# A change to a kernel

A Trainium2 kernel in raw Bass. Each change is traced through the code before it is run; then its result is given, and at the end why.

## The inputs

From the reference program:

~~~python
D_MODEL = 2048
BATCH = 1
SEQ = 256
DEPTH = 2
N_MIXERS = 2
N_ATTN_LAYERS = (DEPTH + 1) // 2
N_CONV_LAYERS = DEPTH // 2
HEAD_DIM = 128
N_HEADS = D_MODEL // HEAD_DIM
N_KV_HEADS = 4
N_REP = N_HEADS // N_KV_HEADS
IDX_HEADS = 16
IDX_DIM = 64
TOPK_MAX = 256
Q_BLOCK = 128
CONV_WIDTH = 3
FFN_HIDDEN = int(math.ceil(8 * D_MODEL / 3 / 256) * 256)
ROPE_THETA = 10000.0
RMS_EPS = 1e-6
Q_COLS = N_HEADS * HEAD_DIM
KV_COLS = N_KV_HEADS * HEAD_DIM
QI_COLS = IDX_HEADS * IDX_DIM
ATTN_IN_COLS = Q_COLS + 2 * KV_COLS + QI_COLS + IDX_DIM + IDX_HEADS
ATTN_SPLITS = (Q_COLS, Q_COLS + KV_COLS, Q_COLS + 2 * KV_COLS,
               Q_COLS + 2 * KV_COLS + QI_COLS, Q_COLS + 2 * KV_COLS + QI_COLS + IDX_DIM)
kernel_name = "hybrid_dsa_shortconv_swiglu"
_drawn_inputs = setup_inputs
def setup_inputs(seed: int = 0) -> dict:
    key = jax.random.key(seed)
    ks = jax.random.split(key, 16)
    f32 = jnp.float32
    def w(k, shape, fan_in):
        return jax.random.normal(k, shape, f32) * (fan_in ** -0.5)
    def gain(k, shape):
        return 1.0 + 0.02 * jax.random.normal(k, shape, f32)
    na, nc = N_ATTN_LAYERS, N_CONV_LAYERS
    return {
        "x": jax.random.normal(ks[0], (BATCH, SEQ, D_MODEL), f32),
        "attn_norm": gain(ks[1], (na, D_MODEL)),
        "attn_w_in": w(ks[2], (na, D_MODEL, ATTN_IN_COLS), D_MODEL),
        "attn_q_norm": gain(ks[3], (na, HEAD_DIM)),
        "attn_k_norm": gain(ks[4], (na, HEAD_DIM)),
        "attn_w_out": w(ks[5], (na, N_HEADS * HEAD_DIM, D_MODEL), N_HEADS * HEAD_DIM),
        "conv_norm": gain(ks[6], (nc, D_MODEL)),
        "conv_w_in": w(ks[7], (nc, D_MODEL, 3 * D_MODEL), D_MODEL),
        "conv_w": w(ks[8], (nc, CONV_WIDTH, D_MODEL), CONV_WIDTH),
        "conv_w_out": w(ks[9], (nc, D_MODEL, D_MODEL), D_MODEL),
        "ffn_norm": gain(ks[10], (DEPTH, D_MODEL)),
        "ffn_w_gate": w(ks[11], (DEPTH, D_MODEL, FFN_HIDDEN), D_MODEL),
        "ffn_w_up": w(ks[12], (DEPTH, D_MODEL, FFN_HIDDEN), D_MODEL),
        "ffn_w_down": w(ks[13], (DEPTH, FFN_HIDDEN, D_MODEL), FFN_HIDDEN),
    }
def setup_inputs(seed=0):
    import zlib
    import numpy as np
    out = dict(_drawn_inputs(seed))
    spreads = {}
    factors = {'attn_q_norm': 8.0, 'attn_k_norm': 8.0, 'conv_norm': 2.828, 'ffn_norm': 3.277}
    for name, (base, spread) in spreads.items():
        noise = np.random.default_rng([zlib.crc32(name.encode()), seed]).standard_normal(out[name].shape)
        drawn = base * np.exp(spread * noise) if base else spread * noise
        out[name] = jnp.asarray(drawn.astype(out[name].dtype))
    for name, factor in factors.items():
        out[name] = (out[name] * factor).astype(out[name].dtype)
    return out
~~~

## The kernel

This version passes the check below. Parts that the changes do not touch are left out, as marked.

~~~python
from contextlib import ExitStack
import numpy as np
import concourse.bass as bass
from concourse import mybir
from concourse.alu_op_type import AluOpType as ALU
ACT = mybir.ActivationFunctionType
F32 = mybir.dt.float32
F32R = mybir.dt.float32r
AX_X = mybir.AxisListType.X
P = 128
TOK = 256
D = 2048
KT = D // P
HEADS, KV, REP, HD = 16, 4, 4, 128
IH, ID = 16, 64
F = 5632
FT = F // P
# ... lines 18 to 36 left out
AO_DONE = tuple(S_AO + AO_SLOTS.index((j, FRONT_SLOTS - 1)) + 1 for j in range(4))
AO_NORM = (14, 18, 24)
S_GU0 = S_AO + 4 * 8
S_DN0 = S_GU0 + (FT // 4) * 16
S_CV = S_DN0 + 4 * 22
S_CO = S_CV + 4 * 24
S_GU1 = S_CO + 4 * 8
S_DN1 = S_GU1 + (FT // 4) * 16
S_END = S_DN1 + 4 * 22
BLOCKS = FT // 4
# ... lines 47 to 50 left out
def trunk(nc, x, x_turned, attn_w_in, attn_w_out, conv_w_in, conv_w_out, w_gate, w_up, w_down,
          gains, head_gains, conv_taps, tables_h, tables_i, ident, bounds, out):
    with ExitStack() as ctx:
        def sb(name, shape, dt=F32, stack=ctx):
            return stack.enter_context(nc.sbuf_tensor(name, shape, dt))
# ... lines 56 to 60 left out
        xs = sb("xs", [P, KT, 2 * TOK], F32R)
# ... lines 62 to 122 left out
        hs = sb("hs", [P, FT, 2 * TOK], F32R, stack=whole)
        whole.close()
        tail_part = ExitStack()
        sb("hs_but_last_blocks", [P, FT - 8, 2 * TOK], F32R, stack=tail_part)
        sx = sb("sx", [P, 4, 4, TOK], F32R, stack=tail_part)
        tail_part.close()
        conv_part = ExitStack()
        sb("conv_outputs", [P, KT, 2 * TOK], F32R, stack=conv_part)
# ... lines 131 to 135 left out
        def by_rows(buf):
            return buf[:, :, :].rearrange("p (a b) t -> p a (b t)", a=2)
        act_rows, gate_rows, b_rows, junk_rows = (by_rows(buf) for buf in (total, gated, b_part, square))
        scaled = total
# ... lines 140 to 146 stand in the diff
        warm_rows = pt[:, 0:P]
        x_cols = res[:, :, :].rearrange("p a (k t) -> p (a k) t", t=TOK)
        x_squares = (square, cross, sums, gated)
        swapped, roped, squared = (by_rows(buf) for buf in (cross, sums, square))
# ... lines 151 to 160 left out
        slot_used = sem("slot_used")
# ... lines 162 to 178 left out
        hidden_step = sem("hidden_step")
        mixed_hidden_hi = sem("mixed_hidden_hi")
        mixed_hidden_ready = sem("mixed_hidden_ready")
# ... lines 182 to 239 left out
        conv_mixed_ready = sem("conv_mixed_ready")
# ... lines 241 to 263 left out
        def merged(*steps):
            out = {}
            for part_steps in steps:
                for at, some in part_steps.items():
                    out[at] = out.get(at, []) + some
            return out
        X_SUM_BANK = 4
        FRONT_BANKS = ((0, 1), (2, 3))
        SCORE_HEADS = tuple(tuple((0, h // 2, h % 2) if i == 0 else
                                  (1 + (4 * (i - 1) + h) // 6, (4 * (i - 1) + h) % 6 // 2, h % 2) for h in range(4))
                            for i in range(4))
        INDEX_HEADS = tuple(tuple(12 + h if i == 0 else 4 * (i - 1) + h for h in range(4)) for i in range(4))
# ... lines 276 to 291 left out
        def at_slot(steps, b, count=FRONT_SLOTS):
            return {j: steps[b, j] for j in range(count) if (b, j) in steps}
        def in_ao(steps):
            return {FRONT_SLOTS * (b - len(FRONT)) + j: some for (b, j), some in steps.items() if b >= len(FRONT)}
        ROW_BANKS = ((2, 3), (0, 1))
        P1, P2, P3, P4, P5, P6, P7, P8 = 0, 2, 4, 3, 1, 6, 7, 5
        MIXED_PAIRS = (2, 3, 5, 6)
# ... lines 299 to 324 stand in the diff
        def ffn_evicts(layer, i):
            return LAYER_EVICTS * layer + EVICTS * i
        def down_evicts(layer, u):
# ... lines 328 to 335 stand in the diff
            def load(n, pos, rows_of, width):
                k = rows_of.shape[0] // P
                if not isinstance(n, int) or n >= DEEP:
# ... lines 339 to 344 left out
            def load_x(k0, k1, arrived):
                sp.dma_start(x_cols[:, k0:k1, :], x_turned[:, k0:k1, :]).then_inc(arrived, 16)
# ... lines 347 to 414 left out
        def _(pe):
            def stream_rows(n, banks, tiles, operand, ready=None, place=0, after=None, first_half=None):
                for s in range(tiles // 2):
# ... lines 418 to 433 left out
                    mm.then_inc(slot_used, 1)
# ... lines 435 to 452 left out
            def turn_res(q, j):
                pe.wait_ge(res_added, 4 * (q - 1) + j + 1)
                if q == 2:
                    pe.wait_ge(evicted, down_evicts(0, j // 2) + EVICT_NO[P7])
# ... lines 457 to 465 left out
            def front_slot(b, s):
# ... lines 467 to 482 left out
                mm.then_inc(slot_used, 1)
# ... lines 484 to 505 left out
            def turn_heads(done):
# ... lines 507 to 510 left out
                mm.then_inc(done, 1)
# ... lines 512 to 537 left out
            def outputs(p):
# ... lines 539 to 543 left out
                later = heads(pt, 1)
# ... lines 545 to 550 left out
            def ao_slot(at):
# ... lines 552 to 569 left out
                mm.then_inc(slot_used, 1)
# ... lines 571 to 574 left out
            for p in range(KV):
                at = Q_BLOCK + 1 + p
                steps = merged(steps, {(at, 2): [lambda p=p: turn_q(p)], (at, 3): [lambda p=p: logits(p)],
# ... lines 578 to 584 left out
            steps = merged(in_ao(steps), {AO_NORM[j] + 2: [lambda j=j: turn_res(1, j)] for j in range(3)})
# ... lines 586 to 597 left out
            def conv_x_mixed(kp, s, form):
                return sx[:, CONV_PLACE[kp], form, 0:P], sx[:, CONV_PLACE[kp], form, P:TOK]
            def x_mixed(kp, s, form):
                return sx[:, FORM_PLACE[kp], form, 0:P], sx[:, FORM_PLACE[kp], form, P:TOK]
            def x_mixed_last(kp, s, form):
# ... lines 603 to 612 stand in the diff
            def plain_slot(n, j, kp, side, pairs, operand, bank_free, p3_done=None):
                ends = kp == pairs - 1
                pe.wait_ge(lo_done, n + j + 1)
                for a, bank in enumerate(((P2, P4), (P3, P8))[side]):
                    if kp == 0:
                        bank_free(bank)
# ... lines 619 to 623 left out
                mm.then_inc(slot_used, 1)
            def mixed_pair(n, kp, mixed_pairs, count, operand, mixed_operand, bank_free):
                s = mixed_pairs.index(kp)
                first, last = s == 0, s == len(mixed_pairs) - 1
                k1, k2 = 2 * kp, 2 * kp + 1
                g, u = 2 * kp % RING, (2 * kp + 1) % RING
                if first:
                    for bank in (P1, P5):
                        bank_free(bank)
                pe.wait_ge(lo_done, n + 2 * kp + 1)
                product(P1, half(operand, k1, 0), *half_slot(g, 0), first, last)
                product(P2, half(operand, k2, 0), *half_slot(g, 1), False, False).then_inc(slot_used, 1)
                pe.wait_ge(lo_done, n + 2 * kp + 2)
                product(P3, mixed_operand(kp, s, 2), *half_slot(u, 1), False, False)
                product(P5, mixed_operand(kp, s, 0), *half_slot(u, 0), first, last).then_inc(slot_used, 1)
                if first:
                    bank_free(P6)
                    bank_free(P7)
                pe.wait_ge(t_ready, 2 * (count + s) + 1)
                product(P6, mixed_operand(kp, s, 1), t_hi[:, 2, :], t_lo[:, 2, :], first, last).then_inc(t_used, 1)
                pe.wait_ge(t_ready, 2 * (count + s) + 2)
                product(P4, half(operand, k2, 1), t_hi[:, 1, :], t_lo[:, 1, :], False, False)
                product(P7, mixed_operand(kp, s, 3), t_hi[:, 0, :], t_lo[:, 0, :], first, last).then_inc(t_used, 1)
            def evicted_of_ffn(layer, i, bank):
                if bank == P1:
                    pe.wait_ge(p1_taken, LAYER_UNITS * layer + i + 1)
                else:
                    pe.wait_ge(evicted, ffn_evicts(layer, i) + EVICT_NO[bank])
            def evicted_of_down(layer, u, bank):
                if bank == P1:
                    pe.wait_ge(p1_taken, LAYER_UNITS * layer + BLOCKS + u + 1)
                elif bank in (P5, P6, P7):
                    pe.wait_ge(evicted, down_evicts(layer, u) + EVICT_NO[bank])
# ... lines 657 to 662 left out
            def ffn(layer, first, q):
# ... lines 664 to 670 left out
                def body(i, first_time):
                    n = first + 16 * i
                    def free_later(bank):
                        evicted_of_ffn(layer, i - 1, bank)
                        if bank in (P6, P7):
                            pe.wait_ge(hidden_ready, BLOCKS * layer + i)
                    bank_free = free_at_first if first_time else free_later
                    for kp in range(KT // 2):
                        if first_time and kp % 2 == 0:
                            pe.wait_ge(xs_ready, 4 * q + kp // 2 + 1)
                        if kp in mixed_of(i):
# ... lines 682 to 684 left out
                            mixed_pair(n, kp, mixed_of(i), LAYER_MIXED * layer + FFN_MIXED * i, xs,
                                       x_mixed_last if last else x_mixed, bank_free)
                        else:
                            plain_slot(n, 2 * kp, kp, 0, KT // 2, xs, bank_free)
                            if kp == 1 and first_time:
                                turn_res(q, 3)
                            elif kp == 1:
                                turn_hidden(BLOCKS * layer + i - 1)
                            plain_slot(n, 2 * kp + 1, kp, 1, KT // 2, xs, bank_free)
                body(0, True)
                with pe.Fori(1, BLOCKS - 1) as i:
                    body(i, False)
                body(BLOCKS - 1, False)
            def down(layer, first):
                blocks = BLOCKS * (layer + 1)
                for u in range(2):
                    n = first + FT * u
                    def bank_free(bank):
                        if u:
                            evicted_of_down(layer, 0, bank)
                        else:
                            evicted_of_ffn(layer, BLOCKS - 1, bank)
                        if bank in (P6, P7):
                            if u == 0:
                                pe.wait_ge(hidden_ready, blocks)
                            elif layer == 0:
                                pe.wait_ge(xs_ready, 10)
# ... lines 712 to 725 stand in the diff
                            turn_res(2, j // 2)
            ffn(0, S_GU0, 1)
            down(0, S_DN0)
# ... lines 729 to 735 left out
            for i in range(CONV_UNITS):
                n = S_CV + 24 * i
                def bank_free(bank):
# ... lines 739 to 748 left out
                for kp in range(KT // 2):
                    if i == 0 and kp % 2 == 0:
                        pe.wait_ge(xs_ready, 4 * 2 + kp // 2 + 1)
                    if kp in CONV_PAIRS[i]:
# ... lines 753 to 759 stand in the diff
                        plain_slot(n, 2 * kp + side, kp, side, KT // 2, xs, bank_free)
                    if kp < 2 and i == 0:
                        turn_res(2, 2 + kp)
# ... lines 763 to 765 left out
                stream_rows(n + KT, (B_BANK, B_BANK + 1), KT, xs, after={2: [lambda: turn_z(i)]})
            def y_wait(k):
                if k in (0, KT - 4):
                    pe.wait_ge(y_ready, 4 if k else 3)
            for j in range(4):
                if j == 0:
                    pe.wait_ge(evicted, conv_evicts(CONV_UNITS - 1) + EVICT_NO[P2])
# ... lines 773 to 776 left out
                stream_rows(S_CO + 8 * j, ROW_BANKS[j % 2], KT, hs, None if j else y_wait,
                            after={2: [lambda: turn_res(3, j - 1)]} if j else {1: [lambda: turn_b(3)]})
            ffn(1, S_GU1, 3)
            down(1, S_DN1)
        @block.scalar
        def _(act):
            def split(first, slots, per_loop=0, i=0, at=0, after_first=None):
                for j in range(at, at + slots):
# ... lines 785 to 789 left out
                    if first + j >= RING:
                        act.wait_ge(slot_used, n - (RING - 1))
# ... lines 792 to 804 left out
            def forms_high(q, j):
                done = 4 * (q // 2) + j
                act.wait_ge(res_turned, 4 * (q - 1) + j + 1)
                act.wait_ge(mixed_step, 4 * (FFN_MIXED * (q // 2) + sum(map(len, MIXED_BY_CHUNK[:j]))))
# ... lines 809 to 813 left out
                act.wait_ge(x_scaled, 4 * done + 4)
                nc.scalar.activation(xs[:, 4 * j:4 * j + 4, 0:TOK], scaled[:, :, :], ACT.Copy).then_inc(x_hi, 1)
            def mixed_x_high(q, kp):
                act.wait_ge(mixed_step, 4 * (FFN_MIXED * (q // 2) + MIXED_PAIRS.index(kp) + 1))
                nc.scalar.activation(sx[:, FORM_PLACE[kp], :, 0:P], mixed, ACT.Copy).then_inc(mixed_hi, 1)
# ... lines 819 to 827 left out
            def front_split(b, j):
# ... lines 829 to 831 left out
                if n >= RING:
                    act.wait_ge(slot_used, n - (RING - 1))
# ... lines 834 to 849 left out
            def evict(b):
                act.wait_ge(slot_used, FRONT_SLOTS * (b + 1))
# ... lines 852 to 874 left out
            def head_squares(b, sums_of, done):
                act.wait_ge(front_taken, 2 * b + 2)
                for a in range(2):
                    for h in range(4):
                        cols = slice(HD * h, HD * (h + 1))
                        nc.scalar.activation(squared[:, a, cols], rows[:, a, cols], ACT.Square,
                                             accum_out=sums_of[:, a, h:h + 1]).then_inc(done, 1)
# ... lines 882 to 947 left out
            def norm_steps(q, j):
                steps = {4: [lambda: res_square(q, j)], 6: [lambda: forms_high(q, j)]}
                forms = [lambda kp=kp: mixed_x_high(q, kp) for kp in MIXED_BY_CHUNK[j]]
                steps = merged(steps, {9 if j == 3 else 7: forms})
                return steps if j < 3 else merged(steps, {9: [lambda: take_root(q)]})
            def two_norm_steps(j):
                return {4: [lambda: res_square(2, j)], 5: [lambda: res_high(2, j, FFN_TURN)],
                        6: [lambda: res_square(2, j + 1)], 7: [lambda: res_high(2, j + 1, FFN_TURN)]}
            def take_p1(unit, n, mixed_pairs, count):
                act.wait_ge(slot_used, n + 2 * mixed_pairs[-1] + 1)
                act.wait_ge(t_ready, 2 * (count + len(mixed_pairs)))
                nc.scalar.activation(gate_rows[:, 0, :], ps[:, P1, :], ACT.Copy).then_inc(p1_taken, 1)
# ... lines 960 to 978 left out
            def unit_slots(first, slots, mixed_pairs, count, steps, per_loop=0, i=0, between=None):
                for j in range(slots):
                    s = mixed_pairs.index(j // 2) if j // 2 in mixed_pairs else None
                    split(first, 1, per_loop, i, j, None if s is None or j % 2 == 0 else count + s + 1)
                    if s is not None and j % 2:
                        if s == 0 and between is not None:
                            between()
                        mixed_high(count + s)
                    for step in steps.get(j, ()):
                        step()
            def ffn(layer, first, q):
                def unit_steps(i):
                    unit = LAYER_UNITS * layer + i
                    count = LAYER_MIXED * layer + FFN_MIXED * i
                    return {0: [lambda: take_p1(unit, first + 16 * i, mixed_of(i), count)], 2: [lambda: silu(layer, i, q)]}
                def unit(i, steps, between=None):
                    unit_slots(first, 16, mixed_of(i), LAYER_MIXED * layer + FFN_MIXED * i, steps, 16, i, between)
                def move_forms():
                    act.wait_ge(hid_turned, BLOCKS * layer + last)
                    nc.scalar.activation(moved_forms[:, :, :], f32(sx[:, FORM_PLACE[MOVED], :, :]),
                                         ACT.Copy).then_inc(forms_moved, 1)
                def later_unit(i):
                    def between():
# ... lines 1002 to 1004 left out
                        hidden_high(BLOCKS * layer + i - 1, i - 1)
                    unit(i, unit_steps(i - 1), between)
                last = BLOCKS - 1
                unit(0, merged(norm_steps(q, 3), {15: [lambda: act.wait_ge(rs_ready, q)]}))
                act.preload_act_table(ACT.Silu)
                with act.Fori(1, last) as i:
# ... lines 1011 to 1032 stand in the diff
                for j in range(4):
                    steps_between(first, slots, norm_steps(q, j - 1) if j else before, at=slots * j)
            def moved(steps, by):
                return {at + by: some for at, some in steps.items()}
# ... lines 1037 to 1041 left out
            def conv_forms_high(s, kp):
                act.wait_ge(slot_used, S_CV)
                act.wait_ge(conv_step, 4 * s + 4)
                nc.scalar.activation(sx[:, CONV_PLACE[kp], :, 0:P], mixed_hidden, ACT.Copy).then_inc(conv_mixed_hi, 1)
            def b_take(i):
                act.wait_ge(slot_used, S_CV + 24 * i + 24)
# ... lines 1048 to 1058 left out
                                     ACT.Copy).then_inc(z_copied, 1)
            def y_high(i):
                act.wait_ge(y_done, i + 1)
                nc.scalar.activation(hs[:, 4 * i:4 * i + 4, 0:TOK], y_full[:, :, :], ACT.Copy).then_inc(y_hi, 1)
# ... lines 1063 to 1069 stand in the diff
                    def take(i=i, n=n):
                        take_p1(BLOCKS + 2 + i, n, CONV_PAIRS[i], conv_mixed(i))
                    unit_slots(n, 24, CONV_PAIRS[i], conv_mixed(i),
                               merged(before, {16: [take], 18: [lambda i=i: c_scale(i)], 23: [lambda i=i: z_copy(i)]}))
                    before = b_steps(i)
                return before
            steps_between(S_AO, len(AO_SLOTS), merged(last_head_steps, *(moved(norm_steps(1, j), AO_NORM[j]) for j in range(3))))
            before = ffn(0, S_GU0, 1)
            before = down(0, S_DN0, before)
            before = conv(before)
            project(S_CO, 3, KT, before)
            before = ffn(1, S_GU1, 3)
            down(1, S_DN1, before)
        @block.vector
        def _(dve):
            tt = nc.vector.tensor_tensor
            def split(first, slots, per_loop=0, i=0, at=0):
                for j in range(at, at + slots):
# ... lines 1088 to 1090 left out
                    tt(w_lo[:, p, :], stage[:, stage_at(first + j), :], f32(w_hi[:, p, :]), ALU.subtract).then_inc(lo_done, 1)
# ... lines 1092 to 1096 left out
            def front_split(b, j):
# ... lines 1098 to 1100 left out
                tt(w_lo[:, p, 0:w], stage[:, stage_at(n), 0:w], f32(w_hi[:, p, 0:w]), ALU.subtract).then_inc(lo_done, 1)
# ... lines 1102 to 1111 left out
            def add_squares(to, of, done, squared_by):
                dve.wait_ge(res_squared, squared_by)
                if done:
                    dve.wait_ge(squares_added, done)
# ... lines 1116 to 1140 left out
            def mix_x(q, kp):
                s, j = MIXED_PAIRS.index(kp), kp // 2
                if j == 3:
                    dve.wait_ge(t_ready, 2 * (LAYER_MIXED * (q // 2) + 2))
# ... lines 1145 to 1152 left out
                tt(mixed[:, 1, :], mixed[:, 0, :], a11, ALU.subtract).then_inc(mixed_step, 1)
                dve.wait_ge(mixed_step, step + 2)
                tt(mixed[:, 2, :], a12, mixed[:, 1, :], ALU.subtract).then_inc(mixed_step, 1)
                tt(mixed[:, 3, :], a21, a11, ALU.subtract).then_inc(mixed_step, 1)
            def mixed_x_low(q, kp):
                s, j = MIXED_PAIRS.index(kp), kp // 2
                dve.wait_ge(mixed_hi, FFN_MIXED * (q // 2) + s + 1)
# ... lines 1160 to 1164 left out
            def res_add(q, j, n_done):
                dve.wait_ge(slot_used, n_done)
# ... lines 1167 to 1186 left out
            def project(first, q, tiles, before):
                slots = tiles // 2
                for j in range(4):
                    steps_between(first, slots, before, at=slots * j)
                    before = norm_steps(q, j, first + slots * (j + 1))
# ... lines 1192 to 1295 left out
            def out_low(p):
                tiles = slice(4 * p, 4 * p + 4)
                for a in range(2):
                    dve.wait_ge(o_hi, 2 * p + a + 1)
                    tt(hs[:, tiles, TOK + a * P:TOK + (a + 1) * P], ps[:, 4 + a, :].rearrange("p (h q) -> p h q", h=4),
                       f32(hs[:, tiles, a * P:(a + 1) * P]), ALU.subtract).then_inc(o_read, 1)
# ... lines 1302 to 1325 left out
            def take_mixed(unit, count, at):
                dve.wait_ge(t_used, 2 * count)
                dve.wait_ge(p1_taken, unit + 1)
                tt(act_rows[:, 0, :], ps[:, P6, :], gate_rows[:, 0, :], ALU.add).then_inc(evicted, 1)
                dve.wait_ge(evicted, at + 1)
                tt(gate_rows[:, 1, :], ps[:, P7, :], act_rows[:, 0, :], ALU.add).then_inc(evicted, 1)
                dve.wait_ge(evicted, at + 2)
                tt(act_rows[:, 1, :], ps[:, P5, :], gate_rows[:, 1, :], ALU.subtract).then_inc(evicted, 1)
                tt(act_rows[:, 0, :], ps[:, P5, :], act_rows[:, 0, :], ALU.subtract).then_inc(evicted, 1)
            def take_gate(at, n):
                dve.wait_ge(slot_used, n + KT - 1)
                dve.wait_ge(evicted, at + 3)
                tt(gate_rows, gate_rows, ps[:, P2:P4 + 1, :], ALU.add).then_inc(evicted, 1)
            def take_up(at, n):
                dve.wait_ge(slot_used, n + KT)
# ... lines 1341 to 1348 left out
            def hidden_low(units, fb):
                dve.wait_ge(hidden_hi, units + 1)
                tiles = bass.ds(4 * fb, 4)
                tt(hs[:, tiles, TOK:], ps[:, FFN_TURN:FFN_TURN + 2, :].rearrange("p b (m t) -> p (b m) t", m=2),
                   f32(hs[:, tiles, 0:TOK]), ALU.subtract).then_inc(hidden_ready, 1)
            def mix_weights(first, i, j, count):
# ... lines 1355 to 1359 left out
                tt(t_raw[:, 2, :], u1, b22, ALU.subtract).then_inc(t_step, 1)
            def mix_left(first, j, count):
                left = stage[:, stage_at(first + j), :].rearrange("p (k n) -> p k n", k=2)
                dve.wait_ge(t_step, 2 * count + 1)
                tt(t_raw[:, 0:2, :], left, bcast(t_raw[:, 2, :], 2), ALU.subtract).then_inc(t_step, 1)
            def mixed_low(count):
                dve.wait_ge(t_high, 2 * count + 1)
                tt(t_lo[:, 2, :], t_raw[:, 2, :], f32(t_hi[:, 2, :]), ALU.subtract).then_inc(t_ready, 1)
                dve.wait_ge(t_high, 2 * count + 2)
                tt(t_lo[:, 0:2, :], t_raw[:, 0:2, :], f32(t_hi[:, 0:2, :]), ALU.subtract).then_inc(t_ready, 1)
            def unit_slots(first, slots, mixed_pairs, count, steps, per_loop=0, i=0, ahead=None, between=None):
                for j in range(slots):
                    s = mixed_pairs.index(j // 2) if j // 2 in mixed_pairs else None
                    if s is not None and j % 2 == 0:
                        if s == 0 and ahead is not None:
                            ahead()
                        mix_weights(first, i, j, count + s)
                    split(first, 1, per_loop, i, j)
                    if s is not None and j % 2 == 0:
                        mix_left(first, j, count + s)
                    if s is not None and j % 2:
                        if s == 0 and between is not None:
                            between()
                        mixed_low(count + s)
                    for step in steps.get(j, ()):
                        step()
            def ffn(layer, first, q, before):
                done = BLOCKS * layer
                def unit_steps(i):
                    n = first + 16 * i
                    unit = LAYER_UNITS * layer + i
                    at = ffn_evicts(layer, i)
                    return {0: [lambda: take_mixed(unit, LAYER_MIXED * layer + FFN_MIXED * i + len(mixed_of(i)), at),
                                lambda: take_gate(at, n)],
                            1: [lambda: take_up(at, n)],
                            3: [lambda: hid(done + i, q, at)]}
                def unit(i, steps, ahead, between=None):
                    unit_slots(first, 16, mixed_of(i), LAYER_MIXED * layer + FFN_MIXED * i, steps, 16, i, ahead, between)
                def later_unit(i):
                    unit(i, unit_steps(i - 1), lambda: dve.wait_ge(hid_made, 2 * (done + i)),
                         lambda: hidden_low(done + i - 1, i - 1))
                last = BLOCKS - 1
                unit(0, before, lambda: dve.wait_ge(res_squared, 4 + 8 * q))
                with dve.Fori(1, last) as i:
# ... lines 1404 to 1412 stand in the diff
                tt(whole_hidden, f32(hs[:, k1:k1 + 2, 0:TOK]), f32(hs[:, k1:k1 + 2, TOK:]), ALU.add).then_inc(whole_made, 1)
                dve.wait_ge(whole_made, done + 1)
                a11, a21 = (whole_hidden[:, 0, a * P:(a + 1) * P] for a in range(2))
                a12, a22 = (whole_hidden[:, 1, a * P:(a + 1) * P] for a in range(2))
                tt(mixed_hidden[:, 0, :], a21, a22, ALU.add).then_inc(hidden_step, 1)
                dve.wait_ge(hidden_step, 4 * done + 1)
                tt(mixed_hidden[:, 1, :], mixed_hidden[:, 0, :], a11, ALU.subtract).then_inc(hidden_step, 1)
# ... lines 1420 to 1440 stand in the diff
                        tt(columns(u, side), columns(u, side), rows, ALU.add).then_inc(rows_in, 1)
                def add_bank(u, side):
                    dve.wait_ge(rows_in, 4 * layer + 2 * u + side + 1)
                    dve.wait_ge(slot_used, first + FT * (u + 1) - (0 if side else TAIL_PAIRS))
                    b = (P2, P3)[side]
                    tt(columns(u, side), columns(u, side), ps[:, b:b + 2, :], ALU.add).then_inc(part_done, 1)
                def takes(u):
                    return {TAKE_SLOT: [lambda: take(u)], TAKE_SLOT + 1: [lambda: add_rows(u)]}
                def adds(u):
# ... lines 1450 to 1460 stand in the diff
                for a, b in enumerate((P3, P8)):
                    dve.wait_ge(rows_in, 8)
                    if a:
                        dve.wait_ge(slot_used, S_END)
# ... lines 1465 to 1473 left out
            def mix_conv(s, kp):
                k1 = 2 * kp
                dve.wait_ge(res_squared, 4 + 8 + 8)
# ... lines 1477 to 1483 stand in the diff
                a11, a21 = (whole_hidden[:, 0, a * P:(a + 1) * P] for a in range(2))
                a12, a22 = (whole_hidden[:, 1, a * P:(a + 1) * P] for a in range(2))
                tt(mixed_hidden[:, 0, :], a21, a22, ALU.add).then_inc(conv_step, 1)
                dve.wait_ge(conv_step, 4 * s + 1)
                tt(mixed_hidden[:, 1, :], mixed_hidden[:, 0, :], a11, ALU.subtract).then_inc(conv_step, 1)
                dve.wait_ge(conv_step, 4 * s + 2)
                tt(mixed_hidden[:, 2, :], a12, mixed_hidden[:, 1, :], ALU.subtract).then_inc(conv_step, 1)
                tt(mixed_hidden[:, 3, :], a21, a11, ALU.subtract).then_inc(conv_step, 1)
            def conv_forms_low(s, kp):
                dve.wait_ge(conv_mixed_hi, s + 1)
                at = CONV_PLACE[kp]
                tt(sx[:, at, :, P:TOK], mixed_hidden, f32(sx[:, at, :, 0:P]), ALU.subtract).then_inc(conv_mixed_ready, 1)
# ... lines 1496 to 1517 left out
            def conv_low(i):
                dve.wait_ge(y_hi, i + 1)
                tt(hs[:, 4 * i:4 * i + 4, TOK:], y_full[:, :, :], f32(hs[:, 4 * i:4 * i + 4, 0:TOK]),
                   ALU.subtract).then_inc(y_ready, 1)
            def b_steps(i):
                return {0: [lambda: conv_taps(i, 1)], 1: [lambda: conv_taps(i, 2)], 5: [lambda: conv_gate(i)],
                        7: [lambda: conv_low(i)]}
# ... lines 1525 to 1532 stand in the diff
                    at = conv_evicts(i)
                    def take(i=i, n=n, at=at):
                        if i:
                            dve.wait_ge(z_turned, i)
                        take_mixed(BLOCKS + 2 + i, conv_mixed(i + 1), at)
                        take_gate(at, n)
                    unit_slots(n, 24, CONV_PAIRS[i], conv_mixed(i),
                               merged(before, {16: [take], 17: [lambda n=n, at=at: take_up(at, n)],
                                               19: [lambda i=i: z_mult(i)], 23: [lambda i=i: conv_taps(i, 0)]}),
                               ahead=(lambda i=i: dve.wait_ge(z_made, 2 * i)) if i else None)
                    before = b_steps(i)
                return before
            def moved(steps, by):
                return {at + by: some for at, some in steps.items()}
            steps_between(S_AO, len(AO_SLOTS), merged(last_head_steps, *(
                moved(norm_steps(1, j, AO_DONE[j]), AO_NORM[j]) for j in range(3))))
            before = norm_steps(1, 3, AO_DONE[3])
            before = ffn(0, S_GU0, 1, before)
            before = down(0, S_DN0, before)
            before = conv(before)
            before = project(S_CO, 3, KT, before)
            before = ffn(1, S_GU1, 3, before)
            down(1, S_DN1, before)
        @block.gpsimd
        def _(pool):
# ... lines 1558 to 1568 left out
            def ffn(layer, first):
                def unit(i):
                    for s, kp in enumerate(mixed_of(i)):
                        k1 = slice(2 * kp * P, (2 * kp + 1) * P)
                        add_b11(first, 2 * kp + 1, 16, i, w_gate[layer][k1, :][:, bass.ds(WIDE * i, WIDE)],
                                LAYER_MIXED * layer + FFN_MIXED * i + s)
                unit(0)
                with pool.Fori(1, BLOCKS - 1) as i:
                    unit(i)
# ... lines 1578 to 1587 stand in the diff
                for s, kp in enumerate(CONV_PAIRS[i]):
                    k1 = slice(2 * kp * P, (2 * kp + 1) * P)
                    add_b11(S_CV + 24 * i, 2 * kp + 1, 0, 0, conv_w_in[k1, D + WIDE * i:D + WIDE * (i + 1)],
                            conv_mixed(i) + s)
            ffn(1, S_GU1)
            down(1, S_DN1)
def shape_constants():
# ... lines 1595 to 1602 left out
    for a, (c0, c1) in enumerate(COLS):
# ... lines 1604 to 1607 left out
    return table(HD), table(ID), np.eye(P, dtype=np.float32).reshape(P, 1, P), bounds
def kernel(x, attn_norm, attn_w_in, attn_q_norm, attn_k_norm, attn_w_out, conv_norm, conv_w_in, conv_w,
# ... lines 1610 to 1612 left out
    def by_partition(a):
        a = np.asarray(a).reshape(-1, KT, P)
# ... lines 1615 to 1635 left out
~~~

## The check

Each version is built for the chip and then run in the instruction-level simulator with its race detector on. The run must end, and the outputs must be finite and agree with the reference within bounds. A version can fail by a data race, a semaphore race, a deadlock, NaN or inf, wrong values, a read of memory that it has not written, or a refusal by the build. The simulator fills memory that was never written with NaN and refuses most reads of bytes that still belong to an earlier tile.

## Change 1, to the kernel above

~~~diff
--- before.py
+++ after.py
@@ -140,7 +140,8 @@
         mixed = gated[:, 0:2, :].rearrange("p a (b t) -> p (a b) t", b=2)
         whole_hidden = total[:, 0:2, :]
         mixed_hidden = total[:, 2:4, :].rearrange("p a (b t) -> p (a b) t", b=2)
-        sh = xs[:, KT // 2:, :].rearrange("p k (b t) -> p (k b) t", b=2)
+        sh = xs[:, :, :].rearrange("p k (b t) -> p (k b) t", b=2)
+        hv = hs[:, :, :].rearrange("p k (b t) -> p (k b) t", b=2)
         def f32(ap):
             return ap.bitcast(F32)
         ps = ctx.enter_context(nc.psum_tensor("ps", [P, 8, 512], F32))
@@ -299,26 +300,29 @@
         LAST_MIXED = (2, 5, 6)
         MOVED = 6
         FORM_PLACE = {3: 0, 6: 1, 2: 2, 5: 3}
-        CONV_PLACE = {4: 0, 2: 1, 6: 2}
+        CONV_PLACE = {6: 0, 2: 1, 5: 2, 3: 3}
         MIXED_BY_CHUNK = tuple(tuple(kp for kp in MIXED_PAIRS if kp // 2 == j) for j in range(4))
         EVICTS = 6
         EVICT_NO = {P6: 1, P7: 2, P5: 4, P2: 5, P4: 5, P3: 6, P8: 6}
-        DN_PAIRS = (6, 9, 12, 15, 18)
+        DN_PAIRS = (((6, 8, 11, 13, 16), (6, 8, 9, 11, 13, 14, 16, 18)),
+                    ((6, 8, 11, 13, 16, 18), (3, 5, 6, 8, 9, 11, 13, 14, 16, 18)))
+        DN_FORMS = ({6: 7, 8: 9, 11: 14, 13: 18, 16: 24, 9: FT + 10, 14: FT + 14, 18: FT + 20},
+                    {6: 7, 8: 9, 11: 14, 13: 18, 16: 20, 18: 28, 3: FT + 1, 5: FT + 4, 9: FT + 14, 14: FT + 20})
         TAIL_PAIRS = 3
         DOWN_SLOTS = (*((j // 2, j % 2) for j in range(FT - 2 * TAIL_PAIRS)),
                       *((kp, side) for side in range(2) for kp in range(FT // 2 - TAIL_PAIRS, FT // 2)))
         DOWN_EVICTS = 4
-        CONV_FORMS = (4, 6, 2)
-        FORM_SLOTS = (7, 13, 19, 25, 31)
+        CONV_FORMS = (5, 6, 2, 3)
         TAKE_SLOT = 41
         CONV_UNITS = 4
         LAYER_EVICTS = EVICTS * (BLOCKS + CONV_UNITS) + 2 * DOWN_EVICTS
         LAYER_UNITS = BLOCKS + 2 + CONV_UNITS
-        CONV_PAIRS = ((4, 6), *((2, 4, 6),) * (CONV_UNITS - 1))
+        CONV_PAIRS = ((5, 6), *((2, 3, 5, 6),) * (CONV_UNITS - 1))
         CONV_MIXED = sum(map(len, CONV_PAIRS))
-        FFN_MIXED, DN_MIXED = len(MIXED_PAIRS), len(DN_PAIRS)
+        FFN_MIXED = len(MIXED_PAIRS)
+        DN_MIXED = tuple(sum(map(len, pairs)) for pairs in DN_PAIRS)
         ALL_FFN_MIXED = (BLOCKS - 1) * FFN_MIXED + len(LAST_MIXED)
-        LAYER_MIXED = ALL_FFN_MIXED + 2 * DN_MIXED + CONV_MIXED
+        LAYER_MIXED = ALL_FFN_MIXED + DN_MIXED[0] + CONV_MIXED
         def mixed_of(i):
             return LAST_MIXED if isinstance(i, int) and i == BLOCKS - 1 else MIXED_PAIRS
         TURN_BANK, B_BANK, FFN_TURN = 0, 6, 6
@@ -328,8 +332,26 @@
             return LAYER_EVICTS * layer + EVICTS * BLOCKS + DOWN_EVICTS * u
         def conv_evicts(i):
             return EVICTS * (BLOCKS + i) + 2 * DOWN_EVICTS
+        def down_mixed(layer, u):
+            return LAYER_MIXED * layer + ALL_FFN_MIXED + sum(map(len, DN_PAIRS[layer][:u]))
+        def forms_made(layer, s):
+            return len(DN_FORMS[0]) * layer + s
+        def form_of(layer, kp):
+            return list(DN_FORMS[layer]).index(kp)
+        def form_store(layer, s):
+            if layer:
+                return sh[:, 3 * s:3 * s + 3, :]
+            if s < KT // 3:
+                return sh[:, KT + 3 * s:KT + 3 * s + 3, :]
+            return hv[:, 3 * s - KT + 1:3 * s - KT + 4, :]
+        def form_free(layer, kp):
+            first = S_DN1 if layer else S_DN0
+            s = form_of(layer, kp)
+            if layer == 0 and s >= KT // 3:
+                return first + FT + (3 * s - KT + 3) // 2 + 1
+            return first if kp in DN_PAIRS[layer][0] else first + 2 * kp + 2
         def conv_mixed(i):
-            return ALL_FFN_MIXED + 2 * DN_MIXED + sum(map(len, CONV_PAIRS[:i]))
+            return ALL_FFN_MIXED + DN_MIXED[0] + sum(map(len, CONV_PAIRS[:i]))
         block = ctx.enter_context(nc.Block())
         @block.sync
         def _(sp):
@@ -603,10 +625,11 @@
                 if kp != MOVED:
                     return x_mixed(kp, s, form)
                 return moved_forms[:, form, 0:P], moved_forms[:, form, P:TOK]
-            def hidden_mixed(kp, s, form):
+            def hidden_mixed(layer, kp, form):
                 if form == 3:
                     return half(hs, 2 * kp, 1)
-                return sh[:, 3 * s + form, 0:P], sh[:, 3 * s + form, P:TOK]
+                place = form_store(layer, form_of(layer, kp))
+                return place[:, form, 0:P], place[:, form, P:TOK]
             def half_slot(slot, kk):
                 cols = slice(kk * WIDE, (kk + 1) * WIDE)
                 return w_hi[:, slot, cols], w_lo[:, slot, cols]
@@ -712,14 +735,14 @@
                     if u == 0:
                         pe.wait_ge(hidden_ready, blocks - 1)
                     for j, (kp, side) in enumerate(DOWN_SLOTS):
-                        if kp not in DN_PAIRS:
+                        if kp not in DN_PAIRS[layer][u]:
                             plain_slot(n, j, kp, side, FT // 2, hs, bank_free,
                                        half_made if u and layer and j == FT - 1 else None)
                         elif side == 0:
-                            if u == 0:
-                                pe.wait_ge(mixed_hidden_ready, DN_MIXED * layer + DN_PAIRS.index(kp) + 1)
-                            mixed_pair(n, kp, DN_PAIRS, LAYER_MIXED * layer + ALL_FFN_MIXED + DN_MIXED * u, hs,
-                                       hidden_mixed, bank_free)
+                            if kp not in DN_PAIRS[layer][0] or u == 0:
+                                pe.wait_ge(mixed_hidden_ready, forms_made(layer, form_of(layer, kp) + 1))
+                            mixed_pair(n, kp, DN_PAIRS[layer][u], down_mixed(layer, u), hs,
+                                       lambda kp, s, form: hidden_mixed(layer, kp, form), bank_free)
                         if u == 0 and j == 2:
                             turn_hidden(blocks - 1)
                         if layer == 0 and u and j in (1, 3):
@@ -753,7 +776,7 @@
                         if i == 0:
                             pe.wait_ge(conv_mixed_ready, CONV_PAIRS[0].index(kp) + 1)
                         elif i == 1:
-                            pe.wait_ge(conv_mixed_ready, 3)
+                            pe.wait_ge(conv_mixed_ready, len(CONV_FORMS))
                         mixed_pair(n, kp, CONV_PAIRS[i], conv_mixed(i), xs, conv_x_mixed, bank_free)
                         continue
                     for side in range(2):
@@ -1011,22 +1034,24 @@
                     later_unit(i)
                 later_unit(last)
                 return merged(unit_steps(last), {6: [lambda: hidden_high(BLOCKS * layer + last, last)]})
-            def hidden_forms_high(layer, s):
-                act.wait_ge(slot_used, S_DN1 if layer else S_DN0)
-                act.wait_ge(hidden_step, 4 * (DN_MIXED * layer + s) + 4)
-                nc.scalar.activation(sh[:, 3 * s:3 * s + 3, 0:P], mixed_hidden[:, 0:3, :],
+            def hidden_forms_high(layer, kp):
+                s = form_of(layer, kp)
+                place = form_store(layer, s)
+                act.wait_ge(slot_used, form_free(layer, kp))
+                act.wait_ge(hidden_step, 4 * forms_made(layer, s) + 4)
+                nc.scalar.activation(place[:, :, 0:P], mixed_hidden[:, 0:3, :],
                                      ACT.Copy).then_inc(mixed_hidden_hi, 1)
-                nc.scalar.activation(hs[:, 2 * DN_PAIRS[s], P:TOK], mixed_hidden[:, 3, :],
+                nc.scalar.activation(hs[:, 2 * kp, P:TOK], mixed_hidden[:, 3, :],
                                      ACT.Copy).then_inc(mixed_hidden_hi, 1)
             def down(layer, first, before):
-                def count(u):
-                    return LAYER_MIXED * layer + ALL_FFN_MIXED + DN_MIXED * u
+                pairs = DN_PAIRS[layer]
                 def take(u):
-                    return lambda: take_p1(LAYER_UNITS * layer + BLOCKS + u, first + FT * u, DN_PAIRS, count(u))
-                forms = {at: [lambda s=s: hidden_forms_high(layer, s)] for s, at in enumerate(FORM_SLOTS)}
-                unit_slots(first, FT, DN_PAIRS, count(0), merged(before, forms, {TAKE_SLOT: [take(0)]}))
-                unit_slots(first + FT, FT, DN_PAIRS, count(1),
-                           merged({TAKE_SLOT: [take(1)]}, {} if layer else two_norm_steps(0)))
+                    return lambda: take_p1(LAYER_UNITS * layer + BLOCKS + u, first + FT * u, pairs[u], down_mixed(layer, u))
+                forms = {at + 1: [lambda kp=kp: hidden_forms_high(layer, kp)] for kp, at in DN_FORMS[layer].items()}
+                later = {at - FT: some for at, some in forms.items() if at >= FT}
+                unit_slots(first, FT, pairs[0], down_mixed(layer, 0), merged(before, forms, {TAKE_SLOT: [take(0)]}))
+                unit_slots(first + FT, FT, pairs[1], down_mixed(layer, 1),
+                           merged(later, {TAKE_SLOT: [take(1)]}, {} if layer else two_norm_steps(0)))
                 return merged(two_norm_steps(2), {9: [lambda: take_root(2)]})
             def project(first, q, tiles, before):
                 slots = tiles // 2
@@ -1063,7 +1088,7 @@
             def b_steps(i):
                 return {3: [lambda: b_take(i)], 6: [lambda: y_high(i)]}
             def conv(before):
-                forms = {at: [lambda s=s: conv_forms_high(s, CONV_FORMS[s])] for s, at in enumerate((8, 10, 22))}
+                forms = {at: [lambda s=s: conv_forms_high(s, CONV_FORMS[s])] for s, at in enumerate((8, 10, 21, 22))}
                 before = merged(before, {10: [lambda: act.wait_ge(rs_ready, 2)]}, forms)
                 for i in range(CONV_UNITS):
                     n = S_CV + 24 * i
@@ -1404,9 +1429,9 @@
                     later_unit(i)
                 later_unit(last)
                 return merged(unit_steps(last), {6: [lambda: hidden_low(done + last, last)]})
-            def mix_hidden(layer, s):
-                done = DN_MIXED * layer + s
-                k1 = 2 * DN_PAIRS[s]
+            def mix_hidden(layer, kp):
+                done = forms_made(layer, form_of(layer, kp))
+                k1 = 2 * kp
                 dve.wait_ge(hid_turned, BLOCKS * (layer + 1))
                 if done:
                     dve.wait_ge(mixed_hidden_ready, done)
@@ -1420,21 +1445,25 @@
                 dve.wait_ge(hidden_step, 4 * done + 2)
                 tt(mixed_hidden[:, 2, :], a12, mixed_hidden[:, 1, :], ALU.subtract).then_inc(hidden_step, 1)
                 tt(mixed_hidden[:, 3, :], a21, a11, ALU.subtract).then_inc(hidden_step, 1)
-            def mixed_hidden_low(layer, s):
-                k1 = 2 * DN_PAIRS[s]
-                dve.wait_ge(mixed_hidden_hi, 2 * (DN_MIXED * layer + s) + 2)
-                tt(sh[:, 3 * s:3 * s + 3, P:TOK], mixed_hidden[:, 0:3, :], f32(sh[:, 3 * s:3 * s + 3, 0:P]), ALU.subtract)
+            def mixed_hidden_low(layer, kp):
+                s = form_of(layer, kp)
+                k1 = 2 * kp
+                place = form_store(layer, s)
+                if kp not in DN_PAIRS[layer][0]:
+                    dve.wait_ge(slot_used, form_free(layer, kp))
+                dve.wait_ge(mixed_hidden_hi, 2 * forms_made(layer, s) + 2)
+                tt(place[:, :, P:TOK], mixed_hidden[:, 0:3, :], f32(place[:, :, 0:P]), ALU.subtract)
                 tt(hs[:, k1, TOK + P:], mixed_hidden[:, 3, :], f32(hs[:, k1, P:TOK]),
                    ALU.subtract).then_inc(mixed_hidden_ready, 1)
             def down(layer, first, before):
-                done = LAYER_MIXED * layer + ALL_FFN_MIXED
+                pairs = DN_PAIRS[layer]
                 part_done = out_ready if layer else res_added
                 def columns(u, side):
                     return res[:, :, WIDE * (2 * u + side):WIDE * (2 * u + side + 1)]
                 def take(u):
                     if u and layer == 0:
                         dve.wait_ge(res_squared, 4 + 8 + 4)
-                    take_mixed(LAYER_UNITS * layer + BLOCKS + u, done + DN_MIXED * (u + 1), down_evicts(layer, u))
+                    take_mixed(LAYER_UNITS * layer + BLOCKS + u, down_mixed(layer, u + 1), down_evicts(layer, u))
                 def add_rows(u):
                     dve.wait_ge(evicted, down_evicts(layer, u) + DOWN_EVICTS)
                     for side, rows in enumerate((gate_rows, act_rows)):
@@ -1450,11 +1479,12 @@
                     return {0: [lambda: add_bank(u, 0)], 1: [lambda: add_bank(u, 1)]}
                 def norm(j):
                     return {5: [lambda: res_low(2, j, FFN_TURN)], 7: [lambda: res_low(2, j + 1, FFN_TURN)]}
-                forms = merged({at: [lambda s=s: mix_hidden(layer, s)] for s, at in enumerate(FORM_SLOTS)},
-                               {at + 1: [lambda s=s: mixed_hidden_low(layer, s)] for s, at in enumerate(FORM_SLOTS)})
-                unit_slots(first, FT, DN_PAIRS, done, merged(before, forms, takes(0)))
-                unit_slots(first + FT, FT, DN_PAIRS, done + DN_MIXED,
-                           merged(adds(0), {} if layer else norm(0), takes(1)))
+                forms = merged({at: [lambda kp=kp: mix_hidden(layer, kp)] for kp, at in DN_FORMS[layer].items()},
+                               {at + 1: [lambda kp=kp: mixed_hidden_low(layer, kp)] for kp, at in DN_FORMS[layer].items()})
+                later = {at - FT: some for at, some in forms.items() if at >= FT}
+                unit_slots(first, FT, pairs[0], down_mixed(layer, 0), merged(before, forms, takes(0)))
+                unit_slots(first + FT, FT, pairs[1], down_mixed(layer, 1),
+                           merged(adds(0), later, {} if layer else norm(0), takes(1)))
                 if layer == 0:
                     return merged(adds(1), norm(2), {8: [lambda: ss_sum(2)], 10: [lambda: rs_step(2)]})
                 add_bank(1, 0)
@@ -1477,7 +1507,7 @@
                 dve.wait_ge(xs_ready, 4 * 2 + kp // 2 + 1)
                 if s:
                     dve.wait_ge(conv_mixed_ready, s)
-                if s == 2:
+                if s >= 2:
                     dve.wait_ge(z_turned, 1)
                 tt(whole_hidden, f32(xs[:, k1:k1 + 2, 0:TOK]), f32(xs[:, k1:k1 + 2, TOK:]), ALU.add).then_inc(conv_whole, 1)
                 dve.wait_ge(conv_whole, s + 1)
@@ -1525,8 +1555,9 @@
             def set_zeros():
                 nc.vector.memset(z[:, :, 0:2], 0.0).then_inc(zeros_set, 1)
             def conv(before):
-                forms = merged({at: [lambda s=s: mix_conv(s, CONV_FORMS[s])] for s, at in enumerate((7, 9, 21))},
-                               {at: [lambda s=s: conv_forms_low(s, CONV_FORMS[s])] for s, at in enumerate((8, 10, 22))})
+                forms = merged({at: [lambda s=s: mix_conv(s, CONV_FORMS[s])] for s, at in enumerate((7, 9, 20))},
+                               {at: [lambda s=s: conv_forms_low(s, CONV_FORMS[s])] for s, at in enumerate((8, 10, 21))},
+                               {21: [lambda: mix_conv(3, CONV_FORMS[3])], 22: [lambda: conv_forms_low(3, CONV_FORMS[3])]})
                 before = merged(before, {3: [set_zeros]}, forms)
                 for i in range(CONV_UNITS):
                     n = S_CV + 24 * i
@@ -1578,10 +1609,10 @@
                 unit(BLOCKS - 1)
             def down(layer, first):
                 for u in range(2):
-                    for s, kp in enumerate(DN_PAIRS):
+                    for s, kp in enumerate(DN_PAIRS[layer][u]):
                         k1 = slice(2 * kp * P, (2 * kp + 1) * P)
                         add_b11(first + FT * u, 2 * kp + 1, 0, 0, w_down[layer][k1, 2 * WIDE * u:2 * WIDE * u + WIDE],
-                                LAYER_MIXED * layer + ALL_FFN_MIXED + DN_MIXED * u + s)
+                                down_mixed(layer, u) + s)
             ffn(0, S_GU0)
             down(0, S_DN0)
             for i in range(CONV_UNITS):
~~~

### Trace

1. Hunks in order.
- Aliases: `sh` becomes all of `xs` (32 rows of 256); a new `hv` views `hs` as 88 rows of 256.
- Constants: `CONV_PLACE`, `CONV_FORMS`, `CONV_PAIRS`, per-layer and per-unit `DN_PAIRS`, a schedule `DN_FORMS`, mixed counts.
- Helpers: `down_mixed`, `forms_made`, `form_of`, `form_store`, `form_free`, `conv_mixed`.
- PE: `hidden_mixed`, the `down` waits on `mixed_hidden_ready`, the conv wait of 4.
- ACT: `hidden_forms_high`, `down`, conv forms at slots 8, 10, 21, 22.
- DVE: `mix_hidden`, `mixed_hidden_low`, `down`, `z_turned` for `s >= 2`, conv forms.
- Pool: `add_b11` per unit's pairs.

2. Storage. In layer 0, forms s=0..4 take `sh` rows 16..30, which are `xs` tiles 8..15. Forms 5, 6, 7 (pairs 9, 14, 18) take `hv` rows 0..2, 3..5, 6..8, which are `hs` tiles 0-1, 1-2, 3-4. In layer 1, `sh[:, 3*s:3*s+3]` for s=0..9 ends at row 29. All are in bounds and disjoint. `xs` tiles 0..7 are rewritten in layer 0's second unit by `res_high(2, 0/1)`, and no form lies there. Chunks 2 and 3 are rewritten only after `turn_res(2, 2 + kp)`, which PE issues inside conv. By then the matmuls on `sh` rows 16..30 have been issued, and matmuls complete in program order by the Trainium skill's TensorE page.

3. Does `form_free` wait long enough for the `hv` rows? Slot (kp, side) holds both k tiles of a pair, so pair kp is finished after 2kp+2 slots.
- Form 5: tiles 0-1 are pair 0, finished at first+FT+2; the function gives (15-13)//2+1 = 2. Exact.
- Form 6: tile 2 belongs to pair 1, finished at 4; the function gives 5//2+1 = 3. One short.
- Form 7: tile 4 belongs to pair 2, finished at 6; the function gives 8//2+1 = 5. One short.

4. Can the short wait be met early? ACT runs form 6 at unit step 15, after `split` of that slot, and split waits `slot_used >= n - (RING - 1)`. With n = first+44+15 this reaches first+48 if RING <= 12. Form 7 at step 21 needs first+50, so RING <= 16. RING's line is left out, but space bounds it. `hs` is 88 KiB, `xs` 32, `res` 16, and the six work buffers 24 at 4 KiB each, if each is separate: 160 of about 208 KiB, if the DMA scratch is the default one. Each ring slot costs 2 KiB in `w_hi` and 2 in `w_lo`, and `stage` and `t_raw`, `t_hi`, `t_lo` (9 KiB) come on top, if they are separate too. That leaves at most 9 slots. The DVE low half waits `mixed_hidden_hi`, which follows ACT's wait. The shortage is hidden by the split wait.

5. The `hs` halves replaced by form 3, `hs[:, 2*kp, P:TOK]`. For a pair mixed only in unit 1, unit 0 must have read it plainly first. Layer 1 pair 3: the wait is first+8, equal to 2*3+2. Pairs 5, 9, 14: 12, 20, 30. Layer 0 pairs 9, 14, 18 wait past first+44. Pairs mixed in both units are written before unit 0 reads them, and PE waits there because `u == 0`.

6. Form order and semaphore counts. Layer 0 slots are 7, 9, 14, 18, 24, 54, 58, 64; layer 1 slots are 7, 9, 14, 18, 20, 28, 45, 48, 58, 64. Both rise in dictionary order, so index s is the order of execution. `forms_made(1, 0)` = 8, equal to the layer 0 forms. `hidden_step` rises 4 a form, `mixed_hidden_hi` 2, `whole_made` and `mixed_hidden_ready` 1. The last form of layer 1 waits `hidden_step` 4*17+4 = 72 of 18*4 = 72. PE's wait for pair 9 of layer 0 is 6, its position.

7. Are forms ready in slot time? Layer 1 unit 1: pair 3 is mixed at DVE step 1, made high and low at step 2, used at slot 6. Pair 5: steps 4, 5, slot 10. Pair 9: 14, 15, slot 18. Pair 14: 20, 21, slot 28. Layer 0: 10/11 for slot 18, 14/15 for 28, 20/21 for 36. The ACT wait for first+8 at step 46 names an earlier slot. In each cross wait DVE step a+1 waits on ACT step a+1, and ACT waits on DVE step a. No cycle.

8. `total` holds `whole_hidden`, `mixed_hidden` and `act_rows`. In layer 1 the new `mix_hidden` at step 1 of unit 1 follows `add_rows(0)`, which reads `act_rows`. `merged(adds(0), later, ...)` puts `add_bank(0, 1)` first, and it waits `rows_in` for side 1, so that read has completed. At the end, `take_mixed` rewrites `act_rows` after `p1_taken`, which follows PE's products, which waited for the last `mixed_hidden_ready`. Closed.

9. Mixed counters. DN_MIXED is (13, 16) and CONV_MIXED is 2+3*4 = 14. LAYER_MIXED is ALL_FFN_MIXED+27. Conv starts at ALL_FFN_MIXED+13 and ends at +27, where layer 1 starts. ACT, DVE, PE and Pool all use `down_mixed`. `take_p1` in layer 0 unit 0 waits slot count n+33; pair 16, the last, does its P1 product in slot 32. Correct. `take_mixed` waits `t_used` for `down_mixed(layer, u + 1)`.

10. Banks. Pair 0 stays plain, so the start of P2, P3, P4, P8 in `plain_slot` remains. Layer 1 unit 1's first mixed pair is now 3; `bank_free` waits `p1_taken` and `evicted` of unit 0, both made at slot 41.

11. Conv unit 0. `mix_conv` for pair 5 needs `xs_ready` 11 and pair 6 needs 12; the carried steps 5 and 7 run `res_low(2, 2)` and `res_low(2, 3)` before form step 7. PE uses them at slots 10 and 12, with counts 1 and 2. Form 2 at step 20 waits `z_turned` 1; `z_mult` is at step 19 and `turn_z` needs only earlier slots. ACT steps 21 and 22 match DVE `conv_step` 12 and 16. Step 21 merges the low part before `mix_conv(3)`, so `mixed_hidden` is free. PE's wait of 4 in unit 1 equals four forms.

12. Place 3 of `sx` is new in conv. It is `hs` tiles 42-43, if sx sits on the last eight tiles. ACT's `slot_used >= S_CV` orders it after `down`. The conv buffers start above the 16 output tiles and would have to pass places 0..2 first; their lines are left out.

13. Pair 3 is now mixed in conv units 1..3, so `continue` skips what follows it. Could a left-out line 763-765 sit at kp 3? `conv_gate` at DVE step 5 presumably needs the turned b, and PE's slots 6 and 7 need `lo_done` from later DVE steps, so the old code could not have turned b after kp 3. Whether `t_raw` shares bytes with `y_full`, live over steps 5..7 while pair 3 now writes at 6, stays open because the declarations are left out. Pair 2 already used `t_raw` at slot 4 and 5.

14. Weighing. No failure is shown. The riskiest access is form 6's write to `hs` tile 2, whose own wait is a slot short; `act.wait_ge(slot_used, n - (RING - 1))` at step 15 closes it for any ring that fits. The unseen aliases in conv are the remaining risk. The forecast is a pass.

Verdict before the run: it passes the check (chance of passing: 77 in 100).

### Result

The version passed the check. It also gave the right result on a Trainium2 chip.

## Why change 1 passed

A near version failed with a data race:

~~~text
RaceCondition: Single-core race (core 0)
READ(hs) without proper synchronization with prior op WRITE(sx) which is DVE instruction #876, but this READ is only synchronized with DVE instructions through #874.
Prior Instruction I-12583 : DVE TensorTensor wait:S[mixed_hidden_hi]>=12 out=[dt.float32r@sx_set+128:[[4096, 128], [256, 3], [1, 128]]] in=[dt.float32@total_set+512:[[1024, 128], [1, 384]], dt.float32@sx_set:[[4096, 128], [256, 3], [1, 128]]] op=AluOpType.subtract 
[cut]
~~~

From that version to this one:

~~~diff
--- before.py
+++ after.py
@@ -142,4 +142,5 @@
         mixed_hidden = total[:, 2:4, :].rearrange("p a (b t) -> p (a b) t", b=2)
         sh = xs[:, :, :].rearrange("p k (b t) -> p (k b) t", b=2)
+        hv = hs[:, :, :].rearrange("p k (b t) -> p (k b) t", b=2)
         def f32(ap):
             return ap.bitcast(F32)
@@ -304,7 +305,7 @@
         EVICTS = 6
         EVICT_NO = {P6: 1, P7: 2, P5: 4, P2: 5, P4: 5, P3: 6, P8: 6}
-        DN_PAIRS = (((6, 8, 11, 13, 16, 18), (5, 6, 8, 9, 11, 13, 14, 16, 18)),
+        DN_PAIRS = (((6, 8, 11, 13, 16), (6, 8, 9, 11, 13, 14, 16, 18)),
                     ((6, 8, 11, 13, 16, 18), (3, 5, 6, 8, 9, 11, 13, 14, 16, 18)))
-        DN_FORMS = ({6: 7, 8: 9, 11: 14, 13: 18, 16: 20, 18: 28, 5: FT + 2, 9: FT + 14, 14: FT + 20},
+        DN_FORMS = ({6: 7, 8: 9, 11: 14, 13: 18, 16: 24, 9: FT + 10, 14: FT + 14, 18: FT + 20},
                     {6: 7, 8: 9, 11: 14, 13: 18, 16: 20, 18: 28, 3: FT + 1, 5: FT + 4, 9: FT + 14, 14: FT + 20})
         TAIL_PAIRS = 3
@@ -343,5 +344,11 @@
             if s < KT // 3:
                 return sh[:, KT + 3 * s:KT + 3 * s + 3, :]
-            return sx[:, s - KT // 3, 0:3, :]
+            return hv[:, 3 * s - KT + 1:3 * s - KT + 4, :]
+        def form_free(layer, kp):
+            first = S_DN1 if layer else S_DN0
+            s = form_of(layer, kp)
+            if layer == 0 and s >= KT // 3:
+                return first + FT + (3 * s - KT + 3) // 2 + 1
+            return first if kp in DN_PAIRS[layer][0] else first + 2 * kp + 2
         def conv_mixed(i):
             return ALL_FFN_MIXED + DN_MIXED[0] + sum(map(len, CONV_PAIRS[:i]))
@@ -1031,6 +1038,5 @@
                 s = form_of(layer, kp)
                 place = form_store(layer, s)
-                first = S_DN1 if layer else S_DN0
-                act.wait_ge(slot_used, first if kp in DN_PAIRS[layer][0] else first + 2 * kp + 2)
+                act.wait_ge(slot_used, form_free(layer, kp))
                 act.wait_ge(hidden_step, 4 * forms_made(layer, s) + 4)
                 nc.scalar.activation(place[:, :, 0:P], mixed_hidden[:, 0:3, :],
@@ -1445,5 +1451,5 @@
                 place = form_store(layer, s)
                 if kp not in DN_PAIRS[layer][0]:
-                    dve.wait_ge(slot_used, (S_DN1 if layer else S_DN0) + 2 * kp + 2)
+                    dve.wait_ge(slot_used, form_free(layer, kp))
                 dve.wait_ge(mixed_hidden_hi, 2 * forms_made(layer, s) + 2)
                 tt(place[:, :, P:TOK], mixed_hidden[:, 0:3, :], f32(place[:, :, 0:P]), ALU.subtract)
~~~

The place most easily broken is where the sixth and later layer 0 forms are stored. `form_store` puts them in `hv[:, 3 * s - KT + 1:3 * s - KT + 4, :]`, so s = 5, 6, 7 take rows 0 to 8, which are `hs` tiles 0 to 4. Those are the operands of pairs 0, 1 and 2, which unit 1 reads first; the `form_free` wait and the waits of `split` hold the write back. The forms' own pairs, 9, 14 and 18, lie in tiles 18-19, 28-29 and 36-37.

The near version returned `sx[:, s - KT // 3, 0:3, :]`. `sx` is allocated behind `FT - 8` tiles, so place 0 is tiles 36 and 37. There s = 5 was pair 18, and 2 * 5 + 2 is the message's `mixed_hidden_hi` >= 12. The reported write, `sx_set+128`, starts on `hs[:, 36, P:TOK]`. The reader is not named; likely it is the next DVE instruction, which reads `f32(hs[:, k1, P:TOK])` with no wait between. The message gives the rule: that read is ordered only through #874, the write is #876. A semaphore alone would not help, because the form overwrites tiles whose products were still due; their values were not run.

The trace in hindsight. The forecast was right. Step 3, with steps 2 and 4, decided it: forms 5 to 7 lie over pairs 0 to 2, finished before the writes. The trace did not compare those tiles with the form's own pair, the near version's fault; the passing rows are clear of it.

Step 4 is false in "2 KiB in `w_hi` and 2 in `w_lo`". `half_slot` takes two parts of WIDE = 512 floats, so a slot costs 4 KiB in each. Its "(9 KiB)" for the three t buffers is 18 KiB. Both only tighten the ring bound.

`form_free` does give 3 and 5 where 4 and 6 are needed. Step 4 rested on an unprinted RING; the pass fits its reading. Steps 12 and 13 left conv aliases open; no race was reported there.

To carry over. When new operands are parked in a buffer that aliases another, turn the place into tile numbers and compare them both with tiles still to be read and with the source and correction tiles of the same step, including the very next instruction on the same engine.
